# A change to a kernel

A Trainium2 kernel in Tile. Each change is traced through the code before it is run; then its result is given, and at the end why.

## The inputs

From the reference program:

~~~python
D_MODEL = 1024
BATCH = 1
SEQ = 256
DEPTH = 2
GRID_W = 64
CTX_LEN = 256
NORM_EPS = 1e-6
RW_HEAD_DIM = 64
RW_DIM = D_MODEL // 2
RW_HEADS = RW_DIM // RW_HEAD_DIM
RW_LORA_W = 32
RW_LORA_A = 32
RW_LORA_G = 96
RW_GN_EPS = 64e-5
RW_COLS = 3 * RW_DIM + 2 * RW_LORA_W + 2 * RW_LORA_A + RW_LORA_G
RW_SPLITS = (RW_DIM, 2 * RW_DIM, 3 * RW_DIM, 3 * RW_DIM + 2 * RW_LORA_W, 3 * RW_DIM + 2 * RW_LORA_W + 2 * RW_LORA_A)
MB_HEAD_DIM = 64
MB_DIM = D_MODEL // 2
MB_HEADS = MB_DIM // MB_HEAD_DIM
MB_GROUPS = 2
MB_STATE = 128
MB_CONV = 5
MB_CHUNK = 128
MB_XBC = MB_DIM + 2 * MB_GROUPS * MB_STATE
MB_COLS = MB_DIM + MB_XBC + 2 * MB_HEADS
MB_SPLITS = (MB_DIM, MB_DIM + MB_XBC)
MIX_IN = RW_COLS + MB_COLS
MIX_OUT = RW_DIM + MB_DIM
NA_HEAD_DIM = 64
NA_HEADS = D_MODEL // NA_HEAD_DIM
NA_KH = 8
NA_KW = 16
NA_QB = 16
NA_KB = 32
D_FF = 2816
N_EXPERTS = 8
TOP_K = 2
kernel_name = 'hybrid_rwkv7_mamba2_natten_moe_dit'
~~~

The reference program's inputs, by name, type and shape:

~~~text
x: float32 [1, 256, 1024]
c: float32 [1, 1024]
ctx: float32 [1, 256, 1024]
c_ctx: float32 [1024]
w_ada: float32 [2, 1024, 6144]
b_ada: float32 [2, 6144]
norm_mix: float32 [2, 1024]
norm_ffn: float32 [2, 1024]
norm_final: float32 [1024]
mix_w_in: float32 [1, 1024, 3312]
mix_w_out: float32 [1, 1024, 1024]
rw_mu: float32 [1, 2, 1760]
rw_w0: float32 [1, 2, 512]
rw_w_up: float32 [1, 2, 32, 512]
rw_a0: float32 [1, 2, 512]
rw_a_up: float32 [1, 2, 32, 512]
rw_g_up: float32 [1, 96, 512]
rw_k_k: float32 [1, 512]
rw_k_a: float32 [1, 512]
rw_r_k: float32 [1, 2, 8, 64]
rw_gn_w: float32 [1, 512]
rw_gn_b: float32 [1, 512]
mb_conv_w: float32 [1, 5, 1024]
mb_conv_b: float32 [1, 1024]
mb_dt_bias: float32 [1, 2, 8]
mb_a_log: float32 [1, 2, 8]
mb_d: float32 [1, 8]
mb_norm_w: float32 [1, 512]
ffn_w1: float32 [1, 1024, 2816]
ffn_w3: float32 [1, 1024, 2816]
ffn_w2: float32 [1, 2816, 1024]
na_w_qkv: float32 [1, 1024, 3072]
na_w_out: float32 [1, 1024, 1024]
na_rpb: float32 [1, 16, 15, 31]
moe_router_w: float32 [1, 1024, 8]
moe_router_b: float32 [1, 8]
moe_w1: float32 [1, 8, 1024, 2816]
moe_w3: float32 [1, 8, 1024, 2816]
moe_w2: float32 [1, 8, 2816, 1024]
~~~

## The kernel

This version passes the check below. Parts that the changes do not touch are left out, as marked.

~~~python
from contextlib import ExitStack
import concourse.bass as bass
import concourse.tile as tile
from concourse import mybir
from concourse._compat import with_exitstack
from concourse.masks import make_identity
F32 = mybir.dt.float32
F32R = mybir.dt.float32r
I32 = mybir.dt.int32
AF = mybir.ActivationFunctionType
OP = mybir.AluOpType
AX = mybir.AxisListType
PSUM = bass.MemoryType.PSUM
D = 1024
KO = 8
NT = 512
FF = 2816
# ... lines 18 to 21 left out
def hybrid_kernel(ctx, tc, a, out):
    nc = tc.nc
    V, S, G, T, SY = nc.vector, nc.scalar, nc.gpsimd, nc.tensor, nc.sync
# ... lines 25 to 82 left out
    Z_COLS = 3312
    zplan = [("dt", 3296, 16), ("B", 2784, 256), ("C", 3040, 256), ("x", 2272, 256), ("x", 2528, 256),
# ... lines 85 to 87 left out
    KS = range(KO)
    ada = {(0, 0): ada_chunks(0, 0)}
    ZM = 7
    zm_ch = [col_chunks(a["mix_w_in"], 0, Z_COLS, c0, w, KS) for _, c0, w in zplan[:ZM]]
# ... lines 92 to 99 left out
    for seg in range(2):
# ... lines 101 to 104 left out
        for ft in (range(0, 6), range(6, 12), range(12, 18), range(18, 22)):
            up = [[col_chunks(a[n], 0, FF, 128 * f, 256, KS) for n in ("ffn_w1", "ffn_w3")] for f in ft[::2]]
# ... lines 107 to 113 left out
    FB = [(f, min(512, FF - f)) for f in range(0, FF, 512)]
    moe_ch = []
    for e in range(NE):
        up = []
# ... lines 118 to 135 left out
    za = pool(zas, "za", "right")
    zcs = ctx.enter_context(ExitStack())
    zc = pool(zcs, "zc", "right")
# ... lines 139 to 146 left out
    def bank(tag="a"):
        turn[0] += 1
        tag = tag.split()[turn[0] % len(tag.split())]
        return pp.tile([128, 512], F32, name=tag, tag=tag, bufs=BANKS[tag])
    ident = cst.tile([128, 128], F32, name="ident")
# ... lines 152 to 164 left out
    for seg in range(2):
        xts.append(s0.tile([128, 2, D], F32, name=f"xt{seg}"))
# ... lines 167 to 169 left out
    def rows(name, ap, n, width=128, split=None):
# ... lines 171 to 174 left out
        t, at = groups[-1]
        dst = t[at:at + n, 0:width]
        if split:
            dst = dst.rearrange("p (a b) -> p a b", b=split)
# ... lines 179 to 210 left out
    for seg in range(2):
# ... lines 212 to 221 left out
        for k in range(0, KO, 2):
# ... lines 223 to 226 left out
            dst = xn[seg][:, k:k + 2, :].rearrange("p k t -> p (k t)")
# ... lines 228 to 237 left out
    G.iota(s8, pattern=[[128, 4], [1, 128]], base=0, channel_multiplier=-64, allow_small_or_imprecise_dtypes=True)
    V.tensor_scalar(sel8, s8, 0.0, None, op0=OP.is_ge)
    V.tensor_scalar(s8, s8, 64.0, None, op0=OP.is_lt)
# ... lines 241 to 251 left out
    mods = [cst.tile([128, 48, 2], F32, name=f"mod{l}") for l in range(2)]
    def ada_part(l, q):
        p = bank()
        for ko in range(KO):
            for h in range(2):
                w = get_raw(ada[l, q][ko][h])
                for x in range(2):
                    j = 2 * h + x
                    T.matmul(p[32 * j:32 * j + 32, :], cpad[:, ko, :], w[:, 512 * x:512 * x + 512], start=ko == 0,
                             stop=ko == KO - 1, skip_group_check=True)
# ... lines 262 to 264 left out
        pick = ident.rearrange("p (j n) -> p j n", n=32)[:, :, 0:2]
        for b in range(4):
            T.matmul(p2[:, 8 * b:8 * b + 8], m[:, 128 * b:128 * b + 128], pick, start=True, stop=True)
        dst = mods[l][:, 16 * q:16 * q + 16, :].rearrange("p (j b) r -> p j b r", b=4)
        src = p2[:, 0:32].rearrange("p (b j r) -> p j b r", j=4, r=2)
        bias = pv(f"ba{l}", 16 * q, 16).rearrange("p (j b) -> p j b", b=4)
        for r in range(2):
            V.tensor_tensor(dst[:, :, :, r], src[:, :, :, r], bias, OP.add)
    def scale_cols(l, which, name):
        g = cst.tile([128, KO, 2], F32, name=f"g{l}{which}")
        V.scalar_tensor_tensor(g, mods[l][:, which * 8:which * 8 + 8, :], 1.0,
                               pv(name, 0, 8)[:, :, None].to_broadcast([128, KO, 2]), OP.add, OP.mult)
        return g
    MOD = (1, 0)
    def finish_rstd(pool_, st, n, mul, add):
        k = st.shape[1]
        r = pool_.tile([128, 4, 8], F32, name="rstd", tag="rstd", bufs=2)[:, :k, :n]
        V.tensor_scalar(r, st, mul, add, op0=OP.mult, op1=OP.add)
# ... lines 283 to 285 left out
    def rows_of(r, o, tag="a"):
        _, k, n = r.shape
        p = bank(tag)
        for t in range(k):
            T.transpose(p[0:n, 128 * t:128 * t + 128], r[:, t, :], ident)
        V.tensor_copy(o[0:n, 0:128 * k], p[0:n, 0:128 * k])
        return o
    def norm_mod(h, m, g, shift, hi, lo, pool_, o=0, tag="a", eng=None):
        st = bank(tag)
        step = KO if eng else 2
        for k0 in range(0, KO, step):
# ... lines 297 to 302 left out
            for j in range(2):
                for t in range(2):
                    T.matmul(st[:, t:t + 1], sq[:, j, 128 * t:128 * t + 128], ones[:, 0:1], start=k0 + j + t == 0,
                             stop=k0 + step + j == KO + 1 and t == 1, skip_group_check=True)
        r = finish_rstd(pool_, st[:, 0:2].rearrange("p (t n) -> p t n", n=1), 1, 1.0 / D, EPS)
# ... lines 308 to 310 left out
        for ko in range(KO):
# ... lines 312 to 315 left out
            S.activation(x, t, AF.Identity, bias=b)
            if lo is not None:
                V.scalar_tensor_tensor(lo[:, ko, o:o + 256], t, b, x.bitcast(F32), OP.add, OP.subtract)
    def split(hi, lo, src, eng="v"):
        if eng == "v":
            V.tensor_copy(hi, src)
        else:
            S.activation(hi, src, AF.Copy)
        V.tensor_tensor(lo, src, hi.bitcast(F32), OP.subtract)
    def split_ws(i, eng=None):
# ... lines 326 to 332 left out
        for k0 in range(0, n, step):
            m = min(step, n - k0)
            ks = slice(k0 // w0, (k0 + m) // w0)
            x = w[:, ks]
            hi, lo = (wpool[0].tile([128, size], F32R, name=x, tag=x, bufs=nsplit[0])[:, :m] for x in ("whi", "wlo"))
            if len(shape) == 2:
                hi, lo = (y.rearrange("p (k m) -> p k m", m=w0) for y in (hi, lo))
            if i in pool_hi:
                G.tensor_copy(hi, x)
            else:
                S.activation(hi, x, AF.Copy)
            on_pool = 0 <= i - mo_first and (lambda n, k: n<30 and n%3==0)(i - mo_first, k0 // step)
            (G if on_pool else eng or V).tensor_tensor(lo, x, hi.bitcast(F32), OP.subtract)
            out_.append((ks, hi, lo))
# ... lines 347 to 381 stand in the diff
    zg = [zo[seg].tile([96, 256], F32, name=f"zg{seg}") for seg in range(2)]
    sz = zo2.tile([128, 4, NT], F32, name="sz")
    xm = zo2.tile([128, 4, NT], F32, name="xm")
    Bm = zo2.tile([128, 2, NT], F32, name="Bm")
    Cm = zo2.tile([128, 2, NT], F32, name="Cm")
    zdt = zo2.tile([16, NT], F32, name="zdt")
    def segs(x):
        return x.rearrange("p (s t) -> p s t", s=2)
    def shift(d, z, mt, m):
        q = slice(0, m)
        z = z[q]
        S.activation(d, z, AF.Identity, scale=c0v[q, mt:mt + 1])
        V.scalar_tensor_tensor(d[:, 1:], z[:, :255], pv("mup", mt, 1, q), d[:, 1:], OP.mult, OP.add)
        V.scalar_tensor_tensor(d[:, :255], z[:, 1:], pv("mun", mt, 1, q), d[:, :255], OP.mult, OP.add)
    def conv(dst, p, ct):
        S.activation(dst, p, AF.Identity, scale=cwh[:, 16 + ct:17 + ct], bias=cbh[:, ct:ct + 1])
        d, z = segs(dst), segs(p)
# ... lines 399 to 403 left out
        silu2(dst, dst)
    def silu2(dst, half):
        t = zc.tile([128, NT], F32, name="th", tag="th", bufs=2)
        S.activation(t, half, AF.Tanh)
        V.scalar_tensor_tensor(dst, t, 1.0, half, OP.add, OP.mult)
# ... lines 409 to 412 left out
    def z_use(kind, c0, w):
        def use(m, p):
            m0 = 128 * m
            ft = (c0 + m0) // 128
            if kind == "lora":
                for seg in range(2):
                    shift((zg if m else zl)[seg], p[:, 256 * seg:256 * seg + 256], 12 + m, min(w - m0, 128))
            elif kind in "rkv":
                dst = {"r": rT, "k": kT, "v": vT}[kind]
                for seg in range(2):
                    shift(dst[seg][:, ft % 4, :], p[:, 256 * seg:256 * seg + 256], ft, 128)
            elif kind == "dt":
                S.activation(zdt, p[0:16], AF.Copy)
            elif kind == "g":
                half = zc.tile([128, NT], F32, name="gh", tag="th", bufs=2)
                S.activation(half, p, AF.Copy, scale=0.5)
                silu2(sz[:, (c0 + m0 - 1760) // 128, :], half)
            else:
                ct = (c0 + m0 - 2272) // 128
                conv(xm[:, ct, :] if ct < 4 else (Bm[:, ct - 4, :] if ct < 6 else Cm[:, ct - 6, :]), p, ct)
        return use
# ... lines 434 to 436 left out
    for h in range(2):
        G.iota(io[64 * h:64 * h + 64, :, 0:64], pattern=[[0, 2], [1, 64]], base=0, channel_multiplier=-1,
               allow_small_or_imprecise_dtypes=True)
    sgn = c0.tile([128, 1], F32, name="sgn")
    V.memset(sgn[0:64], -0.5)
    V.memset(sgn[64:128], 1.0)
    V.tensor_scalar(mk[:, 0, :], io[:, 0, 0:64], 0.0, sgn, op0=OP.is_ge, op1=OP.mult)
    V.tensor_scalar(mk[:, 1, :], io[:, 1, 0:64], 0.0, sgn, op0=OP.is_gt, op1=OP.mult)
    mkf = mk.rearrange("p a t -> p (a t)")
    tri = []
    for d in range(2):
        io1 = io
        t1 = c0.tile([128, 2, 65], F32, name=f"tri{d}")
        base, cm = ((0, 1), (127, -1))[d]
        G.iota(io1, pattern=[[-64, 2], [-1, 65]], base=base, channel_multiplier=cm, allow_small_or_imprecise_dtypes=True)
        V.tensor_scalar(t1, io1, 0.0, DECAY, op0=OP.is_lt, op1=OP.mult)
        G.iota(io2, pattern=[[-64, 2], [0, 65]], base=base - 32, channel_multiplier=cm, allow_small_or_imprecise_dtypes=True)
        V.tensor_scalar(io2, io2, 0.0, DECAY, op0=OP.is_lt, op1=OP.mult)
# ... lines 455 to 461 stand in the diff
    S.dma_start(up[0:64, :], a["rw_w_up"][0].rearrange("d l c -> (d l) c"))
    S.dma_start(up[64:128, :], a["rw_a_up"][0].rearrange("d l c -> (d l) c"))
    gup = mkp.tile([96, 512], F32, name="gup")
    S.dma_start(gup, a["rw_g_up"][0])
    mbs = ctx.enter_context(ExitStack())
    mb = pool(mbs, "mb", "right")
    def bt(shape, name, tag=None, bufs=1):
        return mb.tile(shape, F32, name=name, tag=tag or name, bufs=bufs)
    tm2 = []
    df = bt([128, 128], "df")
    G.iota(df, pattern=[[1, 128]], base=0, channel_multiplier=-1, allow_small_or_imprecise_dtypes=True)
    for d in range(2):
        m = bt([128, 128], f"tmk{d}")
        V.tensor_scalar(m, df, 0.0, None, op0=(OP.is_ge, OP.is_le)[d])
        tm2.append(m)
# ... lines 477 to 483 left out
    for j in range(4):
        T.transpose(p[:, 16 * j:16 * j + 16], zdt[:, 128 * j:128 * j + 128], ident[0:16, 0:16])
    x = bt([128, 4, 16], "dx")
    V.tensor_tensor(x, p[:, 0:64].rearrange("p (j n) -> p j n", n=16), dtb[:, None, :].to_broadcast([128, 4, 16]), OP.add)
    u = bt([128, 4, 16], "du")
    V.scalar_tensor_tensor(u, x, -1.0, x, OP.mult, OP.max)
    S.activation(u, u, AF.Exp, scale=-1.0)
    w = bt([128, 4, 16], "dw")
    V.tensor_scalar(w, u, 2.0, None, op0=OP.add)
# ... lines 493 to 500 left out
    V.tensor_scalar(x, x, 0.0, None, op0=OP.max)
# ... lines 502 to 504 left out
    V.tensor_tensor(Ad, dts, ang[:, None, :].to_broadcast([128, 4, 16]), OP.mult)
# ... lines 506 to 514 left out
    V.tensor_tensor(dec, tot, cs, OP.subtract)
# ... lines 516 to 519 left out
    for j in range(4):
        T.transpose(p[0:16, 128 * j:128 * j + 128], cs[:, j, :], ident)
    csr = bt([16, NT], "csr", "cb", bufs=2)
    V.tensor_copy(csr, p[0:16])
    G.dma_start(cscr, csr)
    order = ([0, 1, 2, 3], [1, 0, 3, 2])
    for g_ in range(2):
        hq = slice(4 * g_, 4 * g_ + 4)
        Btk = bt([128, 4, 128], "Btk")
        p = bank("b")
        for j in range(4):
            T.transpose(p[:, 128 * j:128 * j + 128], Bm[:, g_, 128 * j:128 * j + 128], ident)
        S.activation(Btk, p.rearrange("p (j n) -> p j n", j=4), AF.Copy)
# ... lines 533 to 535 left out
        for jj in range(2):
            p = bank("b")
            for k in range(2):
                for h in range(2):
                    T.transpose(p[:, 256 * k + 128 * h:256 * k + 128 * h + 128],
                                xm[:, 2 * g_ + h, 256 * jj + 128 * k:256 * jj + 128 * k + 128], ident)
            for k in range(2):
                j = 2 * jj + k
                for d in range(2):
                    V.tensor_tensor(Xd[d][:, j], p[:, 256 * k:256 * k + 256].rearrange("p (h f) -> p h f", f=64),
                                    dts[:, j, 8 * d + 4 * g_:8 * d + 4 * g_ + 4, None].to_broadcast([128, 4, 64]), OP.mult)
        for i in range(3):
            for d in range(2):
                j = order[d][i]
                n_ = slice(8 * d + 4 * g_, 8 * d + 4 * g_ + 4)
                xd = bt([128, 4, 64], "xdd", bufs=2)
                G.tensor_tensor(xd, Xd[d][:, j], dec[:, j, n_, None].to_broadcast([128, 4, 64]), OP.mult)
# ... lines 553 to 557 left out
                else:
                    G.tensor_tensor(Sst[d][i], Sst[d][i - 1], etot[:, j, n_, None].to_broadcast([128, 4, 64]), OP.mult)
# ... lines 560 to 563 left out
        for j in range(4):
            js = slice(128 * j, 128 * j + 128)
            T.matmul(p[:, js], Bm[:, g_, js], Cm[:, g_, js], start=True, stop=True)
        for d in range(2):
            V.tensor_tensor(Gm[d], p.rearrange("p (j t) -> p j t", j=4), tm2[d][:, None, :].to_broadcast([128, 4, 128]),
                            OP.mult)
        for hp in (2 * g_, 2 * g_ + 1):
            Yp = bank("ch")
            for d in range(2):
                LE = []
                for p_ in range(2):
                    n = 8 * d + 2 * hp + p_
                    cb = bt([128, NT], "cb", bufs=2)
                    G.dma_start(cb, dram_row(cscr, n))
                    ec = bt([128, NT], "ec", bufs=3)
                    S.activation(ec, cb, AF.Exp)
                    lt = bt([128, 4, 128], "lt", bufs=4)
                    for j in range(4):
                        V.tensor_scalar(lt[:, j, :], cb[:, 128 * j:128 * j + 128], cs[:, j, n:n + 1], 0.0,
                                        op0=OP.subtract, op1=OP.min)
                    S.activation(lt, lt, AF.Exp)
                    V.tensor_tensor(lt, lt, Gm[d], OP.mult)
                    G.tensor_tensor(ec, ec, Cm[:, g_, :], OP.mult)
                    LE.append((lt, ec))
                for j in range(4):
                    js = slice(128 * j, 128 * j + 128)
                    for p_, (lt, ec) in enumerate(LE):
                        T.matmul(Yp[64 * p_:64 * p_ + 64, js], Xd[d][:, j, 2 * hp + p_ - 4 * g_, :], lt[:, j, :],
                                 start=d + j == 0, stop=False, skip_group_check=True)
                    if (d, j) in Sin:
                        for p_, (lt, ec) in enumerate(LE):
                            T.matmul(Yp[64 * p_:64 * p_ + 64, js], Sin[d, j][:, 2 * hp + p_ - 4 * g_, :], ec[:, js],
                                     start=False, stop=d == 1 and j == 3, skip_group_check=True)
            for seg in range(2):
                y = moS[seg][:, 4 + hp, :]
                tk = slice(256 * seg, 256 * seg + 256)
                V.scalar_tensor_tensor(y, xm[:, hp, tk], mbd[:, hp:hp + 1], Yp[:, tk], OP.mult, OP.add)
                V.tensor_tensor(y, y, sz[:, hp, tk], OP.mult)
        st = bank("b")
        for h in range(2):
            sq = bt([128, NT], "sqm", "cb", bufs=2)
            for seg in range(2):
                S.activation(sq[:, 256 * seg:256 * seg + 256], moS[seg][:, 4 + 2 * g_ + h, :], AF.Square)
            for j in range(4):
                T.matmul(st[:, j:j + 1], sq[:, 128 * j:128 * j + 128], ones[:, 0:1],
                         start=h == 0 and j == 0, stop=h == 1 and j == 3, skip_group_check=True)
        r = finish_rstd(mb, st[:, 0:4].rearrange("p (j n) -> p j n", n=1), 1, 1.0 / 256, EPS)
        rt = rows_of(r, bt([1, NT], "rowst", "lt", bufs=4), "b")
        p = bank("b")
        T.matmul(p, ones[0:1, :], rt[0:1, :], start=True, stop=True)
        for hp in (2 * g_, 2 * g_ + 1):
            for seg in range(2):
                y = moS[seg][:, 4 + hp, :]
                V.scalar_tensor_tensor(y, y, pv("mnw", hp), p[:, 256 * seg:256 * seg + 256], OP.mult, OP.mult)
    mbs.close()
    zs2.close()
    def key_norms(seg):
        st = bank("y")
        for hp in range(4):
            sq = c0.tile([128, 256], F32, name="sqk", tag="scr", bufs=1)
            S.activation(sq, kT[seg][:, hp, :], AF.Square, scale=pv("kk", hp))
            for t in range(2):
                T.matmul(st[:, 8 * t + 2 * hp:8 * t + 2 * hp + 2], sq[:, 128 * t:128 * t + 128], blk[:, ::64],
                         start=hp == 0 and t == 0, stop=hp == 3 and t == 1, skip_group_check=True)
        r = mkp.tile([128, 2, 8], F32, name="rk8")
        S.activation(r, st[:, 0:16].rearrange("p (t n) -> p t n", t=2), AF.Sqrt)
        V.tensor_scalar(r, r, 1e-12, None, op0=OP.max)
        V.reciprocal(r, r)
# ... lines 632 to 638 stand in the diff
            for seg in range(2):
                S.activation(zl[seg][0:64, :], zl[seg][0:64, :], AF.Tanh)
                S.activation(zg[seg], zg[seg], AF.Tanh, scale=0.5)
                G.tensor_scalar(zg[seg], zg[seg], 0.5, 0.5, op0=OP.mult, op1=OP.add)
    zcs.close()
    zas.close()
    mxs = ctx.enter_context(ExitStack())
    mxp = [pool(mxs, "mx0")]
    NB = [4, 2]
    TG = {"yrw": "ic", "sqf": "sg", "rh": "kd", "tm": "w0p", "rb": "sg", "Xu": "Xu", "Au": "Au", "X0": "Au"}
    def mt(shape, name, tag=None, bufs=1):
        return mxp[0].tile(shape, F32, name=name, tag=tag or TG.get(name, name), bufs=bufs)
    a0h = c0.tile([128, 8], F32, name="a0h")
    V.tensor_scalar(a0h, pv("a0", 0, 8), 0.5, None, op0=OP.mult)
    kah = c0.tile([128, 4], F32, name="kah")
# ... lines 654 to 662 stand in the diff
        return x.rearrange("p (c t) -> p c t", t=64)
    RB = "b"
    def prepare(seg, hp, krow, parts):
        AAm, bonus, g, e0 = parts
        i = hp % 2
        bonus, g, e0 = bonus[:, i], g[:, i], e0[:, i]
        r_, k_, v_, zl_ = rT[seg][:, hp, :], kT[seg][:, hp, :], vT[seg][:, hp, :], zl[seg]
        f0 = 128 * hp
        AR = mt([128, 2, 4, 128], "AR", bufs=NB[0])
        w0p = mt([128, 2, 128], "w0p")
        G.dma_start(w0p, dram(a["rw_w0"], f0, [[0, 128], [512, 2], [1, 128]]))
        vr = mt([128, 256], "vr", bufs=2)
        S.activation(vr, v_[:, ::-1], AF.Copy)
        kk = mt([128, 256], "kk")
        p = bank(RB)
# ... lines 678 to 699 stand in the diff
        V.scalar_tensor_tensor(ic, ic, 1.0, kk[:, None, :].to_broadcast([128, 2, 256]), OP.add, OP.mult)
        EE = mt([128, 2, 2, 4, 65], "EE")
        for d in range(2):
            p = bank(RB)
            for t in range(2):
                T.matmul(p[:, 130 * t:130 * t + 130], sg[:, d, 1 - t if d else t, :], tri[d], start=True, stop=True)
            for s_ in range(2):
                S.activation(EE[:, s_, d].rearrange("p c t -> p (c t)"), p[:, 0:260], AF.Exp, scale=(1.0, -1.0)[s_])
        Ep, En = EE[:, 0], EE[:, 1]
        V.tensor_tensor(g[:, :, 0:3], Ep[:, :, 0:3, 64], En[:, :, 1:4, 0], OP.mult)
        V.tensor_copy(g[:, :, 3], Ep[:, :, 3, 64])
        V.tensor_copy(e0, En[:, :, 0, 0])
        BK = mt([128, 2, 4, 128], "BK")
        BG = mt([128, 2, 4, 128], "BG", bufs=2)
        for d in range(2):
            V.tensor_tensor(BK[:, d, :, 0:64], timed(ic[:, d], d), En[:, d, :, 1:65], OP.mult)
            V.tensor_tensor(BK[:, d, :, 64:128], timed(kd[:, d], d), En[:, d, :, 1:65], OP.mult)
            V.tensor_tensor(AR[:, d, :, 64:128], timed(kk, d), Ep[:, d, :, 0:64], OP.mult)
            V.tensor_tensor(AR[:, d, :, 0:64], timed(r_, d), Ep[:, d, :, 1:65], OP.mult)
            G.tensor_tensor(BG[:, d], BK[:, d], g[:, d, :, None].to_broadcast([128, 4, 128]), OP.mult)
            ps = [bank("ch b") for p_ in range(2)]
            for c in range(4):
                for p_ in range(2):
                    q = slice(64 * p_, 64 * p_ + 64)
                    T.matmul(ps[p_][:, 128 * c:128 * c + 128], BK[q, d, c, :], AR[q, d, c, :], start=True, stop=True)
            for p_ in range(2):
                u = 16 * i + 8 * d + 4 * p_
                V.tensor_tensor(AAm[:, u:u + 4, :], ps[p_].rearrange("p (c x) -> p c x", c=4),
                                mkf[:, None, :].to_broadcast([128, 4, 128]), OP.mult)
        V.tensor_tensor(kd, kd, r_[:, None, :].to_broadcast([128, 2, 256]), OP.mult)
        rb = mt([128, 2, 128], "rb")
        for d in range(2):
            G.tensor_scalar(rb[:, d, :], blk, pv("rk", 4 * d + hp), None, op0=OP.mult)
        p = bank(RB)
        for d in range(2):
# ... lines 735 to 740 stand in the diff
        i = hp % 2
        for d in range(2):
            p = bank(tag)
            for c in range(4):
                T.transpose(p[:, 128 * c:128 * c + 128], BG[:, d, c, :], ident)
            S.activation(TB[:, 8 * d:8 * d + 8, :].rearrange("q (p c) f -> q c p f", c=4),
                         p.rearrange("q (c p f) -> q c p f", c=4, p=2), AF.Copy, scale=sgn)
# ... lines 748 to 756 stand in the diff
        for h, AA in enumerate(AAs):
            for i in range(2):
                o = 64 * h + 32 * i
                V.transpose(out=Au[o:o + 32], in_=AA[32 * i:32 * i + 32, :, 64 + 32 * i:96 + 32 * i].rearrange("p u t -> p t u"))
        Xu = mt([n_, 32, 32], "Xu")
        G.memset(Xu, 0.0)
        G.memset(Xu.rearrange("p t s -> p (t s)")[:, ::33], 1.0)
        for s in range(31):
            n, m = 31 - s, s + 1
            tm = mt([n_, 256], "tm")[:, :n * m].rearrange("p (a b) -> p a b", b=m)
            V.tensor_tensor(tm, Au[:, s + 1:, s:s + 1].to_broadcast([n_, n, m]),
                            Xu[:, s:s + 1, 0:m].to_broadcast([n_, n, m]), OP.mult)
            V.tensor_tensor(Xu[:, s + 1:, 0:m], Xu[:, s + 1:, 0:m], tm, OP.add)
        return Xu
    def unpack(AA, Xu, h):
        X0 = mt([64, 32, 32], "X0")
        o = 64 * h
        V.transpose(out=X0[0:32].rearrange("p u s -> p s u"), in_=Xu[o:o + 32].rearrange("u t s -> u s t"))
        for i in range(2):
            q = slice(32 * i, 32 * i + 32)
# ... lines 777 to 794 stand in the diff
        ws = [(i, d, p_) for i in range(2) for d in range(2) for p_ in range(2)]
        first = seg == 0 and c == 0
# ... lines 797 to 836 stand in the diff
            x = AAm[:, 4 * w + c, 0:64]
            T.matmul(Y[q, n0:n0 + 64], TA[:, 4 * w + c, :], x[:, ::-1] if d else x, start=p_ not in ystart,
                     stop=False, skip_group_check=True)
            ystart.add(p_)
        if not first:
            for k in range(4):
# ... lines 843 to 850 stand in the diff
        yf = y.rearrange("p i t -> p (i t)")
        S.activation(yf, Y, AF.Copy)
        p = bank(FB)
        T.matmul(p, blk, yf, start=True, stop=True)
        V.scalar_tensor_tensor(yf, p, -1.0 / 64, yf, OP.mult, OP.add)
        sq = mt([128, 512], "sqf", "Au" if own else None)
        S.activation(sq, yf, AF.Square)
        st = bank(FB)
        for t in range(4):
            T.matmul(st[:, 2 * t:2 * t + 2], sq[:, 128 * t:128 * t + 128], blk[:, ::64], start=t == 0, stop=t == 3,
                     skip_group_check=True)
        r = finish_rstd(mxp[0], st[:, 0:8].rearrange("p (t n) -> p t n", t=4), 2, 1.0 / 64, 64e-5)
        rt = rows_of(r, mt([2, 512], "rowst", "Au" if own else TG.get("sqf", "sqf")), FB)
        p = bank(FB)
        T.matmul(p, sel8[0:2, 0, :], rt, start=True, stop=True)
        V.tensor_tensor(yf, yf, p, OP.mult)
        for i in range(2):
            hp = 2 * h2 + i
            V.tensor_scalar(y[:, i], y[:, i], pv("gnw", hp), pv("gnb", hp), op0=OP.mult, op1=OP.add)
        V.tensor_tensor(y, y, bonus, OP.add)
        p = bank(FB)
        for i in range(2):
            hp = 2 * h2 + i
            T.matmul(p[:, 256 * i:256 * i + 256], gup[:, 128 * hp:128 * hp + 128], zg[seg], start=True, stop=True)
        V.tensor_tensor(moS[seg][:, 2 * h2:2 * h2 + 2, :], y, p.rearrange("p (i t) -> p i t", i=2), OP.mult)
    def mixer(seg):
        for group in ([(0, 1)], [(0,), (1,)])[seg]:
            st = {}
            for h2 in group:
                tag = "b" if len(group) > 1 and h2 else "ch"
                parts = (mt([128, 32, 128], "AA", bufs=NB[1]), moS[seg][:, 2 * h2:2 * h2 + 2, :],
                         mt([128, 2, 2, 4], "gdec", bufs=2), mt([128, 2, 2], "e0", bufs=2))
                pre = [prepare(seg, 2 * h2 + i, krow[seg], parts) for i in range(2)]
                st[h2] = [parts, pre, tag]
                if len(group) == 1:
                    Xu = invert([parts[0]])
                TA = mt([128, 32, 64], "TA", bufs=len(group))
                TB = [mt([128, 16, 64], "TB", ("EE", "BK")[i] if tag == "b" else f"TB{i}") for i in range(2)]
                for i in range(2):
                    operands(seg, 2 * h2 + i, (TA, TB), tag, *pre[i][1:])
                st[h2].append((TA, TB))
            if len(group) > 1:
                Xu = invert([st[h2][0][0] for h2 in group])
            for h, h2 in enumerate(group):
                AA = st[h2][0][0]
                merge(AA, unpack(AA, Xu, h), st[h2][2])
                st[h2].append((bank(("y", "b")[h]), set()))
            for c in range(4):
                for h2 in group:
                    (AA, bonus, g, e0), pre, tag, (TA, TB), (Y, ystart) = st[h2]
                    chain(seg, h2, c, (AA, TA, TB, g, e0), [x[0] for x in pre], Y, ystart, tag)
            for h, h2 in enumerate(group):
                finish(seg, h2, st[h2][4][0], st[h2][0][1], ("y", "b")[h])
    mixer(0)
    for l, q in ((0, 1), (0, 2), (1, 0), (1, 1), (1, 2)):
        ada_part(l, q)
    mxs.close()
    z0s.close()
    mxp[0] = pool(mxs, "mx1")
    NB[:] = 2, 1
    TG.clear()
    TG.update(Xu="EE", Au="BK", X0="BK")
    mixer(1)
    hcs = ctx.enter_context(ExitStack())
    hcp = pool(hcs, "hcp", "right")
    fs = ctx.enter_context(ExitStack())
    fp = pool(fs, "fp", "right")
    g0f = scale_cols(0, 4, "nf0")
    def ft_(shape, name, dt=F32, bufs=1, tag=None):
        return fp.tile(shape, dt, name=name, tag=tag or name, bufs=bufs)
    def residual(l, which, seg):
        def use(ft, p):
            h = hS[seg][:, ft, :]
            V.scalar_tensor_tensor(h, p, mods[l][:, 8 * which + ft, MOD[seg]:MOD[seg] + 1], h, OP.mult, OP.add)
        return use
    def load_h(seg, xt):
        hS[seg] = (hcp, res)[seg].tile([128, KO, 256], F32, name="h", tag=("hc", "h8")[seg])
        for t in range(2):
            G.dma_start(xt[t], a[("ctx", "x")[seg]][0, 128 * t:128 * t + 128, :])
        for k in range(0, KO, 2):
            p = bank()
            for j in range(2):
                for t in range(2):
                    T.transpose(p[:, 256 * j + 128 * t:256 * j + 128 * t + 128], xt[t][:, 128 * (k + j):128 * (k + j) + 128], ident)
            S.activation(hS[seg][:, k:k + 2, :].rearrange("p k t -> p (k t)"), p, AF.Copy)
    def mix_ffn(seg, fill=None):
        x = ft_([128, KO, 256], "xH", F32R), ft_([128, KO, 256], "xL", F32R), TOK
        for k in range(0, KO, 4):
            split(x[0][:, k:k + 4, :], x[1][:, k:k + 4, :], moS[seg][:, k:k + 4, :], "s")
        for i, chs in enumerate(mo_ch[seg]):
            project(chs, [x], lambda m, p: residual(0, 2, seg)(2 * i + m, p))
        x = ft_([128, KO, 256], "xH", F32R), ft_([128, KO, 256], "xL", F32R), TOK
        norm_mod(hS[seg], MOD[seg], g0f, mods[0][:, 24:32, :], x[0], x[1], fp, eng=(None, G)[seg])
        if fill:
            fill()
        for fr, up_, dn in f_ch[seg]:
            gg = ft_([128, 6, 256], "gH", F32R), ft_([128, 6, 256], "gL", F32R), TOK
            for i, (c1, c3) in enumerate(up_):
                s_ = ft_([128, 2, 256], "su", bufs=2)
                def gate(m, p):
                    if seg:
                        S.activation(s_[:, m], p, AF.Silu)
                    else:
                        S.activation(s_[:, m], p, AF.Tanh, scale=0.5)
                        V.scalar_tensor_tensor(s_[:, m], s_[:, m], 1.0, p, OP.add, OP.mult)
                def prod(m, p):
                    V.scalar_tensor_tensor(s_[:, m], s_[:, m], (0.5, 1.0)[seg], p, OP.mult, OP.mult)
                    if m:
                        split(gg[0][:, 2 * i:2 * i + 2, :], gg[1][:, 2 * i:2 * i + 2, :], s_, "s")
                project(c1, [x], gate)
                project(c3, [x], prod)
            for i, chs in enumerate(dn):
                project(chs, [gg], lambda m, p: residual(0, 5, seg)(2 * i + m, p))
# ... lines 964 to 972 left out
    G.iota(sl, pattern=[[1, 128]], base=1, channel_multiplier=0, allow_small_or_imprecise_dtypes=True)
# ... lines 974 to 981 left out
    nt([128, 256 + 2048], "bias", "xH0")
# ... lines 983 to 986 left out
    for n in range(3):
        nt([128, NT], "P", bufs=3)
# ... lines 989 to 992 left out
    norm_mod(hS[0], MOD[0], g1m, mods[1][:, 0:8, :], *xs1[0], npool, tag="ch", eng=G)
    def values_of(seg, xs, tag, gs=range(4)):
        xH, xL = xs
        for i in gs:
            chs = v_ch[seg][i]
            p = bank(tag)
            for k0, ci in chs:
                for ks, wh, wl in split_ws(ci):
                    for t in range(2):
                        ts_, os_ = slice(128 * t, 128 * t + 128), slice(256 * t, 256 * t + 256)
                        for k in range(ks.stop - ks.start):
                            ko = k0 + ks.start + k
                            for x, w in ((xH, wh), (xH, wl), (xL, wh)):
                                T.matmul(p[:, os_], x[:, ko, ts_], w[:, k, :], start=ko + t == 0 and x is xH and w is wh,
                                         stop=ko == KO - 1 and t == 1 and x is xL, skip_group_check=True)
            last = S.activation(v1[:, 2 * seg:2 * seg + 2, 256 * i:256 * i + 256], p.rearrange("p (t m) -> p t m", t=2), AF.Copy)
# ... lines 1009 to 1023 left out
    G.iota(ic1, pattern=[[1, 64]], base=0, channel_multiplier=0, allow_small_or_imprecise_dtypes=True)
# ... lines 1025 to 1028 left out
    V.tensor_scalar(ic1, ic1, 16.0, None, op0=OP.is_lt)
# ... lines 1030 to 1043 left out
    def use_k(seg):
        def use(ft, p):
            for j, q in enumerate(HALF):
                k = kS[ft][:, j, 256 * seg:256 * seg + 256]
                S.activation(k[q], p[q], AF.Copy)
                V.tensor_tensor(k[HALF[1 - j]], p[q], k[q].bitcast(F32), OP.subtract)
# ... lines 1050 to 1058 left out
    for seg in range(2):
        xH, xL = xs1[seg]
        for i, chs in enumerate(k_ch[seg]):
            project(chs, [(xH, xL, TOK)], lambda m, p: use_k(seg)(2 * i + m, p), tag="a b")
        if seg:
            for i, chs in enumerate(q_ch):
                project(chs, [(xH, xL, TOK)], lambda m, p: use_q(2 * i + m, p), tag="a b")
            last = qlast[0]
# ... lines 1067 to 1071 left out
    G.iota(ej, pattern=[[1, 8], [-1, 8]], base=0, channel_multiplier=0, allow_small_or_imprecise_dtypes=True)
    V.tensor_scalar(ej, ej, 0.0, None, op0=OP.is_gt)
    G.iota(ut, pattern=[[1, 128]], base=0, channel_multiplier=-1, allow_small_or_imprecise_dtypes=True)
    V.tensor_scalar(ut, ut, 0.0, None, op0=OP.is_gt)
# ... lines 1076 to 1079 left out
    for ko in range(KO):
# ... lines 1081 to 1084 left out
    bias = nt([128, 256 + 2048], "bias", "xH0")
# ... lines 1086 to 1090 left out
    def scores(n):
        hp, p_, qt = n // 4, n // 2 % 2, n % 2
# ... lines 1093 to 1106 left out
        S.activation(P, p, AF.Exp, scale=-1.0, bias=sm[:, 0:1], accum_out=sm[:, 1:2])
# ... lines 1108 to 1145 left out
    hl = hS[1]
# ... lines 1147 to 1165 left out
    for i, chs in enumerate(no_ch):
# ... lines 1167 to 1189 left out
    for t in range(2):
        ps = [bank("a"), bank("a")]
        for ko in range(KO):
# ... lines 1193 to 1210 left out
    last = V.tensor_scalar(asg, asg, 2.0, None, op0=OP.is_lt)
# ... lines 1212 to 1227 left out
    def gathered(es, ps_, tag="a", mid=None):
        for i, e in enumerate(es):
            for t in range(2):
                last = V.tensor_scalar(oh[:, t, 128 * i:128 * i + 128], sl, ps_[:, t, e:e + 1], None, op0=OP.is_equal)
# ... lines 1232 to 1263 left out
    def scatter(ps, scg, ns_=range(2)):
# ... lines 1265 to 1288 left out
        for _ in range(KO):
# ... lines 1290 to 1298 left out
    def final_norm():
        for t in range(2):
# ... lines 1301 to 1305 left out
            xs = et([128, 22, 128], "xo", ("gH", "gL")[t])
# ... lines 1307 to 1314 left out
    for e in range(NE):
        up, dn = moe_ch[e]
# ... lines 1317 to 1319 left out
        for (f, w), groups_ in zip(FB, up):
            ps = [bank("b"), bank("b")]
# ... lines 1322 to 1329 left out
            s_ = et([128, 512], "su", bufs=2)
# ... lines 1331 to 1337 left out
            src = p[:, 0:w].rearrange("p (k t) -> p k t", k=nb)
# ... lines 1339 to 1369 left out
        ps = [bank("ch"), bank("ch")]
        for h, chs in enumerate(dn):
# ... lines 1372 to 1384 left out
    with tc.If(rv > 128):
        for e in range(NE):
# ... lines 1387 to 1393 left out
            for f, w in FB:
                ps = [bank("b"), bank("b")]
# ... lines 1396 to 1403 left out
                s_ = et([128, 512], "su", bufs=2)
# ... lines 1405 to 1411 left out
            ps = [bank("ch"), bank("ch")]
# ... lines 1413 to 1442 left out
~~~

## The check

Each version is built for the chip and then run in the instruction-level simulator with its race detector on. The run must end, and the outputs must be finite and agree with the reference within bounds. A version can fail by a data race, a semaphore race, a deadlock, NaN or inf, wrong values, a read of memory that it has not written, or a refusal by the build. The simulator fills memory that was never written with NaN and refuses most reads of bytes that still belong to an earlier tile. Tile gives a tile its slot at its first write; tiles of one tag take their slots in the order in which the code first writes them, while other ready work may be reordered; a deadlock over slots is found when the kernel is built.

## Change 1, to the kernel above

~~~diff
--- before.py
+++ after.py
@@ -347,35 +347,38 @@
         return out_
     def project(chs, xs, use, w=256, tag="a"):
         ms = [(m0, min(w, m0 + 128)) for m0 in range(0, w, 128)]
-        bs = [bank(tag) for _ in ms] if len(xs) == 2 else [bank(tag)]
+        x = xs[0]
+        n = x[2].stop - x[2].start
+        per = 512 // n
+        bs = [bank(tag) for _ in ms[::per]]
         k00 = chs[0][0]
         kn = chs[-1][0] + stream[chs[-1][1]][1][0] - k00
         begun = set()
         for k0, ci in chs:
             for ks, wh, wl in split_ws(ci):
                 for i, (m0, m1) in enumerate(ms):
+                    bi, o = i // per, n * (i % per)
                     for k in range(ks.stop - ks.start):
                         kx = k0 + ks.start + k - k00
                         for w_, part in ((wh, 0), (wh, 1), (wl, 0)):
-                            for j, x in enumerate(xs):
-                                bi, o = (i, 256 * j) if len(xs) == 2 else (0, 256 * i)
-                                last = kx == kn - 1 and w_ is wl and (j == 1 if len(xs) == 2 else i == len(ms) - 1)
-                                T.matmul(bs[bi][0:m1 - m0, o:o + 256], w_[:, k, m0:m1], x[part][:, kx, x[2]],
-                                         start=bi not in begun, stop=last, skip_group_check=True)
-                                begun.add(bi)
+                            last = kx == kn - 1 and w_ is wl and (i % per == per - 1 or i == len(ms) - 1)
+                            T.matmul(bs[bi][0:m1 - m0, o:o + n], w_[:, k, m0:m1], x[part][:, kx, x[2]],
+                                     start=bi not in begun, stop=last, skip_group_check=True)
+                            begun.add(bi)
         for i in range(len(ms)):
-            use(i, bs[i] if len(xs) == 2 else bs[0][:, 256 * i:256 * i + 256])
+            use(i, bs[i // per][:, n * (i % per):n * (i % per) + n])
     ada_part(0, 0)
     g0m = scale_cols(0, 1, "nm0")
     TOK = slice(0, 256)
-    aS = [[p_.tile([128, KO, 256], F32R, name=f"a{n}{seg}") for n in "hl"] + [TOK] for seg, p_ in enumerate((zc, za))]
+    aS = [p_.tile([128, KO, NT], F32R, name=f"a{n}") for n, p_ in (("h", zc), ("l", za))] + [slice(0, NT)]
     for ko in range(KO):
         for seg in range(2):
             m = MOD[seg]
             t = xn[seg][:, ko, :]
-            S.activation(aS[seg][0][:, ko, :], t, AF.Identity, scale=g0m[:, ko, m:m + 1], bias=mods[0][:, ko, m:m + 1])
+            ah, al = (x[:, ko, 256 * seg:256 * seg + 256] for x in aS[:2])
+            S.activation(ah, t, AF.Identity, scale=g0m[:, ko, m:m + 1], bias=mods[0][:, ko, m:m + 1])
             V.tensor_scalar(t, t, g0m[:, ko, m:m + 1], mods[0][:, ko, m:m + 1], op0=OP.mult, op1=OP.add)
-            (V, G)[seg].tensor_tensor(aS[seg][1][:, ko, :], t, aS[seg][0][:, ko, :].bitcast(F32), OP.subtract)
+            (V, G)[seg].tensor_tensor(al, t, ah.bitcast(F32), OP.subtract)
     s0s.close()
     rT, kT, vT = [[zo[seg].tile([128, 4, 256], F32, name=f"{n}T{seg}") for seg in range(2)] for n in "rkv"]
     zl = [zo[seg].tile([128, 256], F32, name=f"zl{seg}") for seg in range(2)]
@@ -455,7 +458,7 @@
         V.tensor_tensor(t1, t1, io2, OP.subtract)
         tri.append(t1.rearrange("p a t -> p (a t)"))
     for i in range(ZM):
-        project(zm_ch[i], aS, z_use(*zplan[i]), w=zplan[i][2], tag="a a y")
+        project(zm_ch[i], [aS], z_use(*zplan[i]), w=zplan[i][2], tag="a a y")
     mks = ctx.enter_context(ExitStack())
     mkp = pool(mks, "mkp")
     up = mkp.tile([128, 512], F32, name="up")
@@ -632,7 +635,7 @@
         return rows_of(r, mkp.tile([8, 256], F32, name=f"krow{seg}"), "y")
     krow = []
     for chs, z in zip(zr_ch, zplan[ZM:]):
-        project(chs, aS, z_use(*z), w=z[2], tag="a a y")
+        project(chs, [aS], z_use(*z), w=z[2], tag="a a y")
         if z[:2] == ("v",1280):
             krow += [key_norms(seg) for seg in range(2)]
         if z[0] == "lora":
@@ -654,9 +657,7 @@
     V.tensor_scalar(kah, pv("ka", 0, 4), 0.5, None, op0=OP.mult)
     omk = c0.tile([128, 4], F32, name="omk")
     V.tensor_scalar(omk, kah, -1.0, 1.0, op0=OP.mult, op1=OP.add)
-    Sb = [mkp.tile([128, 8, 128], F32, name=f"Sb{i}") for i in range(2)]
-    for s_ in Sb:
-        G.memset(s_, 0.0)
+    Sb = [mkp.tile([128, 8, 64], F32, name=f"Sb{i}") for i in range(2)]
     def timed(x, d):
         if d:
             x = x[:, ::-1]
@@ -678,22 +679,21 @@
         T.matmul(p[:, 0:256], sel8[:, hp, :], krow, start=True, stop=True)
         V.scalar_tensor_tensor(kk, k_, pv("kk", hp), p[:, 0:256], OP.mult, OP.mult)
         sg = mt([128, 2, 2, 128], "sg")
+        ic = mt([128, 2, 256], "ic")
+        ps = [bank(RB) for d in range(2)]
+        for t in range(2):
+            for d in range(2):
+                q = slice(32 * d, 32 * d + 32)
+                T.matmul(ps[d][:, 128 * t:128 * t + 128], zl_[q, 128 * t:128 * t + 128], up[q, f0:f0 + 128], start=True, stop=True)
         for d in range(2):
-            p = bank(RB)
-            for t in range(2):
-                T.matmul(p[:, 128 * t:128 * t + 128], zl_[32 * d:32 * d + 32, 128 * t:128 * t + 128],
-                         up[32 * d:32 * d + 32, f0:f0 + 128], start=True, stop=True)
-            V.tensor_tensor(sg[:, d], p[:, 0:256].rearrange("p (t f) -> p t f", t=2),
+            q = slice(64 + 32 * d, 96 + 32 * d)
+            T.matmul(ps[d][:, 256:512], up[q, f0:f0 + 128], zl_[q, :], start=True, stop=True)
+        for d in range(2):
+            V.tensor_tensor(sg[:, d], ps[d][:, 0:256].rearrange("p (t f) -> p t f", t=2),
                             w0p[:, d:d + 1, :].to_broadcast([128, 2, 128]), OP.add)
+            S.activation(ic[:, d, :], ps[d][:, 256:512], AF.Tanh, scale=0.5, bias=a0h[:, 4 * d + hp:4 * d + hp + 1])
         S.activation(sg, sg, AF.Tanh, scale=0.5)
         V.tensor_scalar(sg, sg, 0.5, 0.5, op0=OP.mult, op1=OP.add)
-        ic = mt([128, 2, 256], "ic")
-        for d in range(2):
-            p = bank(RB)
-            T.matmul(p[:, 0:256], up[64 + 32 * d:96 + 32 * d, f0:f0 + 128],
-                     zl_[64 + 32 * d:96 + 32 * d, :], start=True, stop=True)
-            S.activation(ic[:, d, :], p[:, 0:256], AF.Tanh, scale=0.5,
-                         bias=a0h[:, 4 * d + hp:4 * d + hp + 1])
         kd = mt([128, 2, 256], "kd")
         V.tensor_scalar(kd, ic, kah[:, hp:hp + 1], omk[:, hp:hp + 1], op0=OP.mult, op1=OP.add)
         V.tensor_tensor(kd, kd, k_[:, None, :].to_broadcast([128, 2, 256]), OP.mult)
@@ -735,6 +735,7 @@
             T.matmul(p[:, 0:256], rb[:, d, :], kd[:, d, :], start=d == 0, stop=d == 1)
         V.tensor_tensor(bonus, p[:, 0:256], v_, OP.mult)
         return AR, BG, vr
+    HALVES = (slice(0, 64), slice(64, 128))
     def operands(seg, hp, parts, tag, BG, vr):
         TA, TB = parts
         TB = TB[hp % 2]
@@ -748,9 +749,11 @@
             p = bank(tag)
             vt = vr if d else vT[seg][:, hp, :]
             for c in range(4):
-                T.matmul(p[64:128, 128 * c:128 * c + 128], vt[:, 64 * c:64 * c + 64], ident, start=True, stop=True)
-            S.activation(TA[64:128, 16 * i + 8 * d:16 * i + 8 * d + 8, :].rearrange("q (p c) f -> q c p f", c=4),
-                         p[64:128].rearrange("q (c p f) -> q c p f", c=4, p=2), AF.Copy)
+                q = HALVES[1 - c % 2]
+                T.matmul(p[q, 128 * (c // 2):128 * (c // 2) + 128], vt[:, 64 * c:64 * c + 64], ident, start=True, stop=True)
+            for e in range(2):
+                S.activation(TA[64:128, 16 * i + 8 * d:16 * i + 8 * d + 8, :].rearrange("q (p c) f -> q c p f", c=4)[:, e::2],
+                             p[HALVES[1 - e], 0:256].rearrange("q (c p f) -> q c p f", c=2, p=2), AF.Copy)
     def invert(AAs):
         n_ = 64 * len(AAs)
         Au = mt([n_, 32, 32], "Au")
@@ -777,18 +780,27 @@
             V.transpose(out=AA[q, :, 64 + 32 * i:96 + 32 * i].rearrange("p u t -> p t u"), in_=Xu[o + 32 * i:o + 32 * i + 32])
         return X0
     def merge(AA, X0, tag):
-        for h in range(2):
-            p = bank(tag)
-            for u in range(16):
-                T.matmul(p[32:64, 32 * u:32 * u + 32], AA[0:32, 16 * h + u, 96:128], X0[0:32, 16 * h + u, :], start=True,
-                         stop=True, tile_position=(0, 32))
-            S.activation(X0[32:64, 16 * h:16 * h + 16, :], p[32:64].rearrange("p (u s) -> p u s", s=32), AF.Copy)
-        for h in range(2):
-            p = bank(tag)
-            for u in range(16):
-                T.matmul(p[0:32, 32 * u:32 * u + 32], X0[32:64, 16 * h + u, :], AA[32:64, 16 * h + u, 96:128], start=True,
-                         stop=True, tile_position=(32, 0))
-            S.activation(AA[0:32, 16 * h:16 * h + 16, 96:128], p[0:32].rearrange("p (u t) -> p u t", t=32), AF.Copy)
+        p = bank(tag)
+        for k in range(8):
+            for j in range(4):
+                u = 8 * j + k
+                T.matmul(p[32 * j:32 * j + 32, 32 * k:32 * k + 32], AA[0:32, u, 96:128], X0[0:32, u, :], start=True,
+                         stop=True, tile_position=(0, 32 * j))
+        for j in range(4):
+            copy(j % 2, X0[32:64, 8 * j:8 * j + 8, :], p[32 * j:32 * j + 32, 0:256].rearrange("p (u s) -> p u s", s=32))
+        p = bank(tag)
+        for k in range(8):
+            for j in range(4):
+                u = 8 * j + k
+                T.matmul(p[32 * j:32 * j + 32, 32 * k:32 * k + 32], X0[32:64, u, :], AA[32:64, u, 96:128], start=True,
+                         stop=True, tile_position=(32, 32 * j))
+        for j in range(4):
+            copy(j % 2, AA[0:32, 8 * j:8 * j + 8, 96:128], p[32 * j:32 * j + 32, 0:256].rearrange("p (u t) -> p u t", t=32))
+    def copy(on_v, dst, src):
+        if on_v:
+            V.tensor_copy(dst, src)
+        else:
+            S.activation(dst, src, AF.Copy)
     def chain(seg, h2, c, parts, ARs, Y, ystart, tag):
         AAm, TA, TB, g, e0 = parts
         TAu = TA.rearrange("q (w c) f -> q w c f", c=4)
@@ -797,40 +809,39 @@
         hs = slice(4 * h2, 4 * h2 + 4)
         s_, sn = Sb[c % 2][:, hs], Sb[1 - c % 2][:, hs]
         if seg and c == 0:
-            for p_ in range(2):
-                q = slice(64 * p_, 64 * p_ + 64)
-                V.tensor_tensor(s_[q, :, q], s_[q, :, q],
-                                e0[q].rearrange("p i d -> p (i d)")[:, :, None].to_broadcast([64, 4, 64]), OP.mult)
-        rh = mt([64, 8, 64], "rh")
+            V.tensor_tensor(s_, s_, e0.rearrange("p i d -> p (i d)")[:, :, None].to_broadcast([128, 4, 64]), OP.mult)
+        rh = mt([64, 2, 4, 64], "rh")
         Rp = bank(tag)
-        for w in range(8):
-            T.matmul(Rp[0:64, 64 * w:64 * w + 64], AAm[64:128, 4 * w + c, 64:128], TA[64:128, 4 * w + c, :],
-                     start=w == 0, stop=first and w == 7, skip_group_check=True, tile_position=(64, 0))
+        for w, (i, d, p_) in enumerate(ws):
+            k = 2 * i + d
+            T.matmul(Rp[HALVES[p_], 64 * k:64 * k + 64], AAm[64:128, 4 * w + c, 64:128], TA[64:128, 4 * w + c, :],
+                     start=k == 0, stop=first and k == 3, skip_group_check=True, tile_position=(64, 64 * p_))
         if not first:
             for k in range(4):
-                T.matmul(Rp[0:64, 128 * k:128 * k + 128], ARs[k // 2][:, k % 2, c, 64:128], s_[:, k, :],
-                         start=False, stop=k == 3, skip_group_check=True)
-        V.tensor_copy(rh, Rp[0:64].rearrange("p (w f) -> p w f", f=64))
+                for q in HALVES:
+                    T.matmul(Rp[q, 64 * k:64 * k + 64], ARs[k // 2][q, k % 2, c, 64:128], s_[q, k, :],
+                             start=False, stop=k == 3, skip_group_check=True)
+        for p_ in range(2):
+            copy(1 - p_, rh[:, p_], Rp[HALVES[p_], 0:256].rearrange("p (k f) -> p k f", f=64))
         p = bank(tag)
-        for w in range(8):
-            T.matmul(p[0:64, 64 * w:64 * w + 64], AAm[0:64, 4 * w + c, 64:128], rh[:, w, :],
-                     start=True, stop=True, tile_position=(0, 0))
-        S.activation(TAu[0:64, :, c, :], p[0:64].rearrange("p (w f) -> p w f", f=64), AF.Copy)
+        for w, (i, d, p_) in enumerate(ws):
+            k = 2 * i + d
+            T.matmul(p[HALVES[p_], 64 * k:64 * k + 64], AAm[0:64, 4 * w + c, 64:128], rh[:, p_, k, :],
+                     start=True, stop=True, tile_position=(0, 64 * p_))
+        for p_ in range(2):
+            copy(1 - p_, TAu[0:64, p_::2, c, :], p[HALVES[p_], 0:256].rearrange("p (k f) -> p k f", f=64))
         if not (seg == 1 and c == 3):
             SP = bank(tag)
             for w, (i, d, p_) in enumerate(ws):
                 k = 2 * i + d
                 T.matmul(SP[64 * p_:64 * p_ + 64, 64 * k:64 * k + 64], TB[w // 4][:, 4 * (w % 4) + c, :],
                          TA[:, 4 * w + c, :], start=True, stop=True)
-            for p_ in range(2):
-                q = slice(64 * p_, 64 * p_ + 64)
-                src = SP[q, 0:256].rearrange("p (k f) -> p k f", k=4)
-                if first:
-                    V.tensor_copy(sn[q, :, q], src)
-                else:
-                    V.tensor_tensor(sn[q, :, q], s_[q, :, q],
-                                    g[q].rearrange("p i d c -> p (i d) c")[:, :, c:c + 1].to_broadcast([64, 4, 64]), OP.mult)
-                    V.tensor_tensor(sn[q, :, q], src, sn[q, :, q], OP.add)
+            src = SP[:, 0:256].rearrange("p (k f) -> p k f", k=4)
+            if first:
+                V.tensor_copy(sn, src)
+            else:
+                V.tensor_tensor(sn, s_, g.rearrange("p i d c -> p (i d) c")[:, :, c:c + 1].to_broadcast([128, 4, 64]), OP.mult)
+                V.tensor_tensor(sn, src, sn, OP.add)
         for w, (i, d, p_) in enumerate(ws):
             n0 = 256 * i + 64 * (3 - c if d else c)
             q = slice(64 * p_, 64 * p_ + 64)
@@ -843,8 +854,9 @@
                 d = k % 2
                 n0 = 256 * (k // 2) + 64 * (3 - c if d else c)
                 x = ARs[k // 2][:, d, c, 0:64]
-                T.matmul(Y[:, n0:n0 + 64], s_[:, k, :], x[:, ::-1] if d else x,
-                         start=False, stop=c == 3 and k == 3, skip_group_check=True)
+                for q in HALVES:
+                    T.matmul(Y[q, n0:n0 + 64], s_[q, k, :], x[q, ::-1] if d else x[q],
+                             start=False, stop=c == 3 and k == 3, skip_group_check=True)
     def finish(seg, h2, Y, bonus, FB):
         own = seg == 0 and h2
         y = mt([128, 2, 256], "yrw", "Xu" if own else None)
~~~

### Trace

1. Hunks in order.
- `project`: one operand `xs[0]` of width `n`; `per = 512 // n` output tiles per PSUM bank; `aS` becomes two `[128, KO, NT]` tiles in `zc` and `za`.
- Two calls pass `[aS]`.
- `Sb` shrinks to `[128, 8, 64]` and loses its memset.
- `prepare`: the `sg` and `ic` matmuls share two banks `ps[d]` of tag `RB`.
- `operands`: `HALVES`; the transposed `vt` goes to alternating partition halves, with two copies.
- `merge`: one bank per stage, four column tiles, ScalarE and VectorE copies.
- `chain`: `Rp`, `p` split by partition half; the state matmuls into `Rp` and `Y` are split by `q`; `rh` reshaped.

2. `project`. With `[aS]`, `n` = 512, `per` = 1: tile i gets bank i, columns 0:512, exactly one bank. `start=bi not in begun` fires once per bank. For `w` = 16, `ms` = [(0,16)], one bank. With `TOK`, `n` = 256, `per` = 2, `ms[::2]` gives one bank, `o` = 0 and 256; the first matmul clears the bank and tile 1 overwrites on clear bits, with `last` at i = 1. The moving operand `x[part][:, kx, 0:512]` holds segment 0 then segment 1, the layout that `z_use` slices at `256 * seg`.

3. `aS` space and writers. Old: `zc` held two tiles of 8·256·4 = 8192 B; new: one of 8·512·4 = 16384 B. `za` likewise, so the totals are equal. The loop writes `ah` and `al` for every `ko` and `seg` before the first `project`. Previously `zc` held segment 0 only; is the high half freed early? `zcs.close()` and `zas.close()` both follow the last `project(chs, [aS], ...)`.

4. `Sb` without its memset. Is an unwritten byte read? seg 0, c = 0: `first` holds, every read of `s_` sits under `if not first` or `if seg and c == 0`, and `V.tensor_copy(sn, src)` fills `Sb[1][:, hs]` on 128 partitions, since `SP` is written for both `p_` and k = 0..3. c = 1 reads `Sb[1]` and writes `Sb[0]`; c = 3 writes `Sb[0]`; seg 1, c = 0 reads `Sb[0]`. Both `h2` run in seg 0, so all eight slices have a writer. The zero off-diagonal blocks that the memset supplied no longer exist.

5. `prepare` banks. Are two live tiles of tag "b" available? `BANKS` is left out; `ps = [bank("b"), bank("b")]` in the expert loop accumulates in two at once, so at least two slots exist. The earlier `p` of tag `RB` is released by its `kk` reader, which depends on neither `ps`.

6. `prepare` row tiles. The stationary operand's start partition fixes the row tile. Issue order on TensorE:
- t = 0: rows 0–31 to `ps[0][:, 0:128]`, rows 32–63 to `ps[1][:, 0:128]`.
- t = 1: rows 0–31 to `ps[0][:, 128:256]`, rows 32–63 to `ps[1][:, 128:256]`.
- then rows 64–95 to `ps[0][:, 256:512]`, rows 96–127 to `ps[1][:, 256:512]`.

All outputs are 128 partitions wide, so each covers four quadrants. Bank `ps[0]` takes row tile 0 and, two instructions later, row tile 64; `ps[1]` takes 32 and then 96. Does anything separate them? No reader stands between: the `sg` add and the `ic` Tanh were moved after both groups. Tile gives two TensorE instructions queue order only. The Trainium skill, "TensorE: Matmul & The Clock Gate", states that matmuls on distinct row groups run concurrently, starting about 4 ns apart. The Trainium skill, "PSUM — Partial Sum Buffer", states that two writes from different row tiles of one tiling mode into one bank and quadrant collide, and that disjoint columns do not help. The old code drew a fresh `p = bank(RB)` for each `d` in each group, one row tile per tile. The new pair `ps[0][:, 128:256]` and `ps[0][:, 256:512]` is an unordered bank conflict, on the first `prepare(0, 0, ...)`.

7. Values there. Every matmul has `start=True, stop=True`; a start clears bits, not data, so columns 0:256 survive the write to 256:512. `ic` now precedes the `sg` Tanh and depends on nothing in it.

8. `operands`. c = 0 goes to `p[64:128, 0:128]`, c = 1 to `p[0:64, 0:128]`, c = 2 to `p[64:128, 128:256]`, c = 3 to `p[0:64, 128:256]`. Copy e = 0 reads the upper half into c = 0, 2; e = 1 reads the lower half into c = 1, 3. Shapes are [64, 2, 2, 64] on both sides. All matmuls contract over 128 rows, so only column tiles differ, which may share a bank.

9. `merge`. Stage one uses row tile 0 with column tiles 0, 32, 64, 96 matching the output partitions; u = 8j + k covers 0..31, and copy j takes columns 0:256 into `X0[32:64, 8j:8j+8]`. Stage two uses row tile 32 in a new tile. The ScalarE and VectorE copies read different quadrants, and Tile serializes same-bank pairs of two engines. `copy` is defined after `merge` but before `mixer(0)` calls it.

10. `chain`, `Rp` flags. w = 0 (p_ = 0, k = 0) and w = 1 (p_ = 1, k = 0) each start in their own two quadrants; k = 1..3 overwrite on clear bits; the state matmuls accumulate. The sums are right. `rh[:, p_, k]` and `TAu[0:64, p_::2]` follow w = 2k + p_.

11. `chain`, `Rp` row tiles, from c = 1 of seg 0. The first group has `tile_position=(64, 64 * p_)`: rows 64–127 write quadrants 0–1 (p_ = 0) and 2–3 (p_ = 1). The state matmul with `q` = 0:64 uses rows 0–63 and writes `Rp[0:64]`, quadrants 0–1. w = 6 (rows 64, partitions 0–63) is followed by w = 7 and then by this matmul (rows 0, partitions 0–63), with no wait. The old state matmul spanned all 128 rows and so overlapped the rows of its neighbour. This is a second row-tile conflict in one bank and quadrant, met later than step 6.

12. `Y`. The two `q` matmuls use rows 0–63 into quadrants 0–1 and rows 64–127 into quadrants 2–3: different row tiles, different quadrants. The preceding writes to `Y[q]` contract over 128 rows. A check by whole bank would object here too, after steps 6 and 11.

13. Weighing. Indices, flags, writers and space close in steps 2–5 and 7–10, so wrong values and unwritten reads are unlikely. The conflict of step 6 is present on every run, as no reader stands between the matmuls, and comes first; step 11 follows. The forecast is a PSUM bank conflict between TensorE row tiles at `ps[d]` in `prepare`, reported as a data race; a refusal of the pattern at build is the lesser possibility.

Verdict before the run: it fails with a data race (chance of passing: 17 in 100).

### Result

The version failed with a data race.

~~~text
PsumBankConflict: PSUM bank conflict (core 0): PE WRITE(b_2251) and the earlier PE WRITE(b_2251) both use PSUM bank 2, partitions 0-31, and nothing orders them: the earlier instruction is PE instruction #951 and engine PE is only synchronized with PE instructions through #943. PSUM collision: two Tensor Engine matmuls from different row tiles (stationary operands at SBUF partitions 0 and 64, tiling mode 32x128) write the same PSUM bank quadrant (partitions 0-127 and 0-127) without ordering. The PE array runs different row tiles of one tiling mode concurrently; on trn2 this is NRT error 1004 (PSUM_COLLISION) at 4 or more fp32 columns per matmul and silently wrong sums at 1-2 columns.
Prior Instruction I-2255 :  PE Matmult out=[dt.float32@b_2251_set+128:[[512, 128], [1, 128]]] in=[dt.float32@up_981_set:[[512, 32], [1, 128]], dt.float32@zl0_402_set+128:[[256, 32], [1, 128]]] start_tensor_calc=True stop_tensor_calc=True tile_size=(32, 128) tile_position=(0, 0) 
Current Instruction I-2257 :  PE Matmult out=[dt.float32@b_2251_set+256:[[512, 128], [1, 256]]] in=[dt.float32@zl0_402_set+16384:[[256, 32], [1, 256]], dt.float32@up_981_set+32768:[[512, 32], [1, 128]]] start_tensor_calc=True stop_tensor_calc=True tile_size=(32, 128) tile_position=(64, 0)  update:S[PE_49]+=5
~~~

## Trying a fix

Step 6 found it: b_2251 is `ps[0]`; I-2255 (position (0, 0), +128) is its t = 1 matmul, I-2257 (position (64, 0), +256) the `ic` matmul. PE is synchronized only through #943, before #951. Step 11's `Rp` slip needs mending too.

~~~diff
--- before.py
+++ after.py
@@ -687,10 +687,12 @@
                 T.matmul(ps[d][:, 128 * t:128 * t + 128], zl_[q, 128 * t:128 * t + 128], up[q, f0:f0 + 128], start=True, stop=True)
         for d in range(2):
-            q = slice(64 + 32 * d, 96 + 32 * d)
-            T.matmul(ps[d][:, 256:512], up[q, f0:f0 + 128], zl_[q, :], start=True, stop=True)
-        for d in range(2):
             V.tensor_tensor(sg[:, d], ps[d][:, 0:256].rearrange("p (t f) -> p t f", t=2),
                             w0p[:, d:d + 1, :].to_broadcast([128, 2, 128]), OP.add)
-            S.activation(ic[:, d, :], ps[d][:, 256:512], AF.Tanh, scale=0.5, bias=a0h[:, 4 * d + hp:4 * d + hp + 1])
+        ps = [bank(RB) for d in range(2)]
+        for d in range(2):
+            q = slice(64 + 32 * d, 96 + 32 * d)
+            T.matmul(ps[d][:, 0:256], up[q, f0:f0 + 128], zl_[q, :], start=True, stop=True)
+        for d in range(2):
+            S.activation(ic[:, d, :], ps[d][:, 0:256], AF.Tanh, scale=0.5, bias=a0h[:, 4 * d + hp:4 * d + hp + 1])
         S.activation(sg, sg, AF.Tanh, scale=0.5)
         V.tensor_scalar(sg, sg, 0.5, 0.5, op0=OP.mult, op1=OP.add)
@@ -816,12 +818,19 @@
             k = 2 * i + d
             T.matmul(Rp[HALVES[p_], 64 * k:64 * k + 64], AAm[64:128, 4 * w + c, 64:128], TA[64:128, 4 * w + c, :],
-                     start=k == 0, stop=first and k == 3, skip_group_check=True, tile_position=(64, 64 * p_))
+                     start=k == 0, stop=(first or p_ == 0) and k == 3, skip_group_check=True, tile_position=(64, 64 * p_))
         if not first:
+            q = HALVES[1]
             for k in range(4):
-                for q in HALVES:
-                    T.matmul(Rp[q, 64 * k:64 * k + 64], ARs[k // 2][q, k % 2, c, 64:128], s_[q, k, :],
-                             start=False, stop=k == 3, skip_group_check=True)
+                T.matmul(Rp[q, 64 * k:64 * k + 64], ARs[k // 2][q, k % 2, c, 64:128], s_[q, k, :],
+                         start=False, stop=k == 3, skip_group_check=True)
         for p_ in range(2):
             copy(1 - p_, rh[:, p_], Rp[HALVES[p_], 0:256].rearrange("p (k f) -> p k f", f=64))
+        if not first:
+            Rs = bank(tag)
+            q = HALVES[0]
+            for k in range(4):
+                T.matmul(Rs[q, 64 * k:64 * k + 64], ARs[k // 2][q, k % 2, c, 64:128], s_[q, k, :],
+                         start=k == 0, stop=k == 3, skip_group_check=True)
+            V.tensor_tensor(rh[:, 0], Rs[q, 0:256].rearrange("p (k f) -> p k f", f=64), rh[:, 0], OP.add)
         p = bank(tag)
         for w, (i, d, p_) in enumerate(ws):
~~~

The four row tiles of `prepare` get separate tiles; a reused slot waits for its readers. In `chain`, `Rp` keeps row tile 64 only, and the rows 0-63 product goes to `Rs`, drawn after the copies of `Rp`, so even two slots of tag "b" beside a held `Y` suffice. The added sum touches partitions 0-63 on every side. Remaining risk: `Y`, where the two row tiles write different quadrants of one bank, or an error in the new layouts. Chance of passing: 80 in 100.

The patched version passed the check.

The run confirms that the patched version passes the simulator's check; it was not run on a chip. The patch cures the fault: each tile of `prepare` has one row tile, and in `chain` `Rp` keeps the rows from 64 while `Rs` takes rows 0–63. It gives up the `sg` and `ic` sharing of two banks, and adds a tile and a VectorE add for each later chunk. No run tested the `chain` hunk alone, so its need is not proven by a run.

## Why change 1 failed

The deciding rule is in the message and in the Trainium skill, "PSUM — Partial Sum Buffer": different row tiles of one tiling mode must not write one bank and quadrant unordered, even at disjoint columns. Before the change each `d` of each group drew its own `p = bank(RB)`, so no tile held two row tiles.

A chip would be harmed: the message gives error 1004 at 4 or more fp32 columns, and these write 128 and 256.

The trace in hindsight. Step 6 decided it. Step 5 rested on the left-out `BANKS` and on partly printed expert-loop lines; the build succeeding settles two slots of "b", and step 13's doubt about a build refusal. Step 11's `Rp` conflict was never reached: the patched version removes it, and no run shows it. Step 12's doubt is settled for the simulator: the patched version leaves the `Y[q]` matmuls as they were, rows 0–63 into partitions 0–63 and rows 64–127 into partitions 64–127 of one bank, and the check passes; on a chip this is not run.

To carry over. When a change packs matmuls that contract over fewer than 128 partitions into a shared PSUM tile, list each one's stationary start partition and output quadrants. Two different row tiles of one tiling mode on one bank and quadrant need separate tiles, a wait or an explicit drain, even at disjoint columns.
